# A change to a kernel

A Trainium2 kernel in Tile for eight cores. Each change is traced through the code before it is run; then its result is given, and at the end why.

## The inputs

From the reference program:

~~~python
D_MODEL = 1024
BATCH = 1
SEQ = 512
DEPTH = 4
N_MIXERS = 3
N_ATTN_LAYERS = (DEPTH + 2) // 3
N_CONV_LAYERS = (DEPTH + 1) // 3
N_POOL_LAYERS = DEPTH // 3
N_HEADS = 8
HEAD_DIM = D_MODEL // N_HEADS // 2
ROT_DIM = HEAD_DIM // 4
ROPE_THETA = 500000.0
Q_BLOCK = 128
LAMBDA_STD = 0.1
CONV_WIDTH = 31
POOL_WINDOWS = (2, 4, 8, 16)
N_POOL_GROUPS = len(POOL_WINDOWS)
POOL_GROUP = D_MODEL // N_POOL_GROUPS
D_FF = int(math.ceil(8 * D_MODEL / 3 / 256) * 256)
ALPHA = float((2 * DEPTH) ** 0.25)
BETA = float((8 * DEPTH) ** -0.25)
LN_EPS = 1e-5
kernel_name = 'hybrid_diffattn_conformer_pool_deepnorm'
_drawn_inputs = setup_float32
def setup_float32(seed: int = 0) -> dict:
    key = jax.random.key(0)
    ks = jax.random.split(key, 24)
    D = D_MODEL
    f32 = jnp.float32
    nrm = lambda k, shape, s: jax.random.normal(k, shape, f32) * s
    return {
        'x': nrm(ks[0], (BATCH, SEQ, D), 1.0),
        'attn_wqkv': nrm(ks[1], (N_ATTN_LAYERS, D, 3 * D), D ** -0.5),
        'attn_wo': nrm(ks[2], (N_ATTN_LAYERS, D, D), BETA * D ** -0.5),
        'attn_lambda': nrm(ks[3], (N_ATTN_LAYERS, 4, HEAD_DIM), LAMBDA_STD),
        'attn_subln_g': 1.0 + nrm(ks[4], (N_ATTN_LAYERS, 2 * HEAD_DIM), 0.02),
        'conv_pw1_w': nrm(ks[5], (N_CONV_LAYERS, D, 2 * D), D ** -0.5),
        'conv_pw1_b': nrm(ks[6], (N_CONV_LAYERS, 2 * D), 0.02),
        'conv_dw_w': nrm(ks[7], (N_CONV_LAYERS, CONV_WIDTH, D), CONV_WIDTH ** -0.5),
        'conv_dw_b': nrm(ks[8], (N_CONV_LAYERS, D), 0.02),
        'conv_ln_g': 1.0 + nrm(ks[9], (N_CONV_LAYERS, D), 0.02),
        'conv_ln_b': nrm(ks[10], (N_CONV_LAYERS, D), 0.02),
        'conv_pw2_w': nrm(ks[11], (N_CONV_LAYERS, D, D), BETA * D ** -0.5),
        'conv_pw2_b': nrm(ks[12], (N_CONV_LAYERS, D), 0.02),
        'pool_w': nrm(ks[13], (N_POOL_LAYERS, N_POOL_GROUPS, POOL_GROUP, POOL_GROUP), BETA * POOL_GROUP ** -0.5),
        'pool_b': nrm(ks[14], (N_POOL_LAYERS, D), 0.02),
        'pool_scale': 1.0 + nrm(ks[15], (N_POOL_LAYERS, D), 0.1),
        'ffn_w13': nrm(ks[16], (DEPTH, D, 2 * D_FF), D ** -0.5),
        'ffn_w2': nrm(ks[17], (DEPTH, D_FF, D), BETA * D_FF ** -0.5),
        'ln1_g': 1.0 + nrm(ks[18], (DEPTH, D), 0.02),
        'ln1_b': nrm(ks[19], (DEPTH, D), 0.02),
        'ln2_g': 1.0 + nrm(ks[20], (DEPTH, D), 0.02),
        'ln2_b': nrm(ks[21], (DEPTH, D), 0.02),
    }
def setup_float32(seed=0):
    import zlib
    import numpy as np
    out = dict(_drawn_inputs(seed))
    spreads = {}
    factors = {'attn_lambda': 5.94,
     'attn_subln_g': 22.256,
     'conv_pw1_b': 8.0,
     'conv_dw_b': 8.0,
     'conv_ln_g': 24.937,
     'conv_ln_b': 23.495,
     'conv_pw2_b': 4.548,
     'pool_b': 4.57,
     'pool_scale': 3.584}
    for name, (base, spread) in spreads.items():
        noise = np.random.default_rng([zlib.crc32(name.encode()), seed]).standard_normal(out[name].shape)
        drawn = base * np.exp(spread * noise) if base else spread * noise
        out[name] = __import__('jax').numpy.asarray(drawn.astype(out[name].dtype))
    for name, factor in factors.items():
        out[name] = (out[name] * factor).astype(out[name].dtype)
    return out
def setup_inputs():
    return {k: jnp.asarray(v).astype(jnp.bfloat16) for k, v in setup_float32(0).items()}
~~~

## The kernel

This version passes the check below. Parts that the changes do not touch are left out, as marked.

~~~python
import math
import numpy as np
import ml_dtypes
import concourse.bass as bass
from concourse import mybir
G8 = [list(range(8))]
BF = mybir.dt.bfloat16
F32 = mybir.dt.float32
ALU = mybir.AluOpType
ACTF = mybir.ActivationFunctionType
AX = mybir.AxisListType
ET = mybir.EngineType
D = 1024
S = 512
HC = 352
DEPTH = 4
NT = 4
ALPHA = float((2 * DEPTH) ** 0.25)
EPS = 1e-5
R8 = ("core_a", "core_b", "hbm")
R4 = ("core_a", "core_b")
MT = [(0, 128), (128, 128), (256, 96)]
SEM = 0.15
WQ = (5.5, 7.0, 8.4)
ACT_LOAD = 1.28
LATE = {}
PEC = 1.0 / 1950.0
# ... lines 28 to 40 left out
def _tables():
# ... lines 42 to 47 left out
    blk = ((qq[:, None] % 16 == qq[None, :] % 16) / 1024.0).astype(np.float32)
# ... lines 49 to 65 left out
    cf = np.concatenate([ident, blk, rope.reshape(128, NT * 32)], 1).astype(np.float32)
    return dict(cb=cb, cf=cf, pm=pm.astype(bf))
class Plan:
    def __init__(self, banks, late):
# ... lines 70 to 72 left out
        self.stage = {}
        self.late = late
        self.table = None
        self.last = 0.0
    def add(self, gen):
        g = [gen, None]
        self._next(g, None)
        self.gens.append(g)
    def _next(self, g, val):
        try:
            g[1] = g[0].send(val)
        except StopIteration:
            g[1] = None
    def release(self, kind, i, t):
# ... lines 87 to 93 stand in the diff
                    continue
                opts, ready, prio, bank, emit = it
                if callable(ready):
                    ready = ready()
                    if ready == math.inf:
                        continue
                bi, bt = None, 0.0
                if bank:
                    fr = self.banks[bank]
                    bi = min(range(len(fr)), key=lambda i: fr[i])
# ... lines 104 to 110 stand in the diff
                    if e == "A" and self.table is None:
                        dur += ACT_LOAD
                    elif tab and tab != self.table:
                        dur += ACT_LOAD
# ... lines 115 to 127 stand in the diff
            if e == "A":
                self.table = tab or self.table or "exp"
            if bank:
                self.banks[bank][bi] = math.inf
            res = None
            if not dry:
                res = emit(e, bi) if bank else emit(e)
            self._next(g, (end + (0.05 if e == "PE" else 0.0), bi, res))
def kernel(tc, ins, outs):
# ... lines 137 to 140 left out
    V, A, PE, POOL = nc.vector, nc.scalar, nc.tensor, nc.gpsimd
    NB = 7
    plan = Plan({"F": NB, "H": 1}, LATE)
    def cp(e, o, i):
        if e == "V":
            V.tensor_copy(o, i)
        elif e == "A":
            A.copy(o, i)
        else:
            POOL.tensor_copy(o, i)
# ... lines 151 to 153 left out
    ):
        bankF = [pp_.tile([128, 512], F32, name=f"bk{i}") for i in range(NB)]
        bankH = [pp_.tile([128, 1024], BF, name="bkh")]
        tiles = {}
        def T(name, shape, dtype):
            if name not in tiles:
                tiles[name] = wp.tile(shape, dtype, name=name)
            return tiles[name]
# ... lines 162 to 164 left out
        identf, blk = cf[:, 0:128], cf[:, 128:256]
# ... lines 166 to 170 left out
        wo = [T(f"wo{j}", [128, 1024], BF) for j in range(2)]
        w13 = [T(f"w13_{l}", [128, 8, 2, HC], BF) for l in range(4)]
        w2 = [T(f"w2_{l}", [128, 3, 1024], BF) for l in range(4)]
# ... lines 174 to 176 left out
        rows = T("rows", [38, 128], BF)
# ... lines 178 to 180 left out
        pls = T("pls", [128, 128], BF)
        pm = T("pm", [128, 3, 128], BF)
        XT = [T(f"XT{t}", [128, 8, 128], BF) for t in range(NT)]
        RB = [T(f"RB{t}", [128, 8, 128], BF) for t in range(NT)]
        PR = [T(f"PR{t}", [128, 128], BF) for t in range(NT)]
        FIN = [XT[t][:].rearrange("f q p -> f (q p)") for t in range(NT)]
        STR = [T(f"STR{t}", [128, 8, 2], F32) for t in range(NT)]
        kT = [T(f"kT{j}", [128, 512], BF) for j in range(2)]
        vS = [T(f"vS{j}", [128, NT, 128], BF) for j in range(2)]
# ... lines 190 to 198 stand in the diff
        last_pe = [None]
        def mm(o, lhsT, rhs, start, stop, **kw):
            last_pe[0] = PE.matmul(o, lhsT, rhs, start=start, stop=stop, **kw)
        def tr(o, i, idn=None):
            last_pe[0] = PE.transpose(o, i, ident if idn is None else idn)
        SY, SC = nc.sync, nc.scalar
        SC.dma_start(out=cb[:], in_=tabs["cb"][:])
        SY.dma_start(out=xin[0][:], in_=ins["x"][0, 0:128, :])
        wqsrc = [ins["attn_wqkv"][j].rearrange("(t p) (s h c) -> p t s h c", p=128, s=3, h=8) for j in range(2)]
# ... lines 208 to 218 left out
        PD.dma_start(out=rows[36:38], in_=ins["attn_subln_g"][:])
        PD.dma_start(out=rows[0:31], in_=ins["conv_dw_w"][0])
        PD.dma_start(out=rows[31:32], in_=ins["conv_dw_b"][:])
# ... lines 222 to 224 left out
        for i, nm in enumerate(("ln1_g", "ln1_b", "ln2_g", "ln2_b")):
# ... lines 226 to 261 left out
        def weights():
            at = 11.0
            for dur, gap, fn in pieces():
                def emit(e, fn=fn):
# ... lines 266 to 275 left out
        nlam = T("nlam", [128, 2], F32)
        sg = T("sg", [128, 2], F32)
# ... lines 278 to 280 left out
        dwb, cg, cbeta, b1a = (rowsT[:, c:c + 1] for c in (31, 32, 33, 34))
        avail = {}
        def need(r, *names):
            return lambda: max([r] + [avail.get(n, math.inf) for n in names])
        def setup():
# ... lines 286 to 289 left out
            def e1(e):
                for j in range(2):
                    V.tensor_tensor(out=lprod[:, j], in0=lv[:, j, :, 0, :], in1=lv[:, j, :, 1, :], op=ALU.mult)
                V.tensor_reduce(out=lsum[:], in_=lprod[:], axis=AX.X, op=ALU.add)
                A.activation(lexp[:], lsum[:], ACTF.Exp)
                for j, i in ((0, 0), (1, 3)):
                    li = 0.8 - 0.6 * math.exp(-0.3 * i)
                    V.tensor_scalar(out=nlam[:, j:j + 1], in0=lexp[:, j, 1:2], scalar1=lexp[:, j, 0:1], scalar2=-li, op0=ALU.subtract, op1=ALU.add)
            end, _, _ = yield ([("V", 1.5)], 11.5, 0, None, e1)
            avail["nlam"] = end + SEM
            def e2(e, b):
                tr(bankH[0][:, 0:38], rows[:], ident[0:38, 0:38])
            end, b, _ = yield ([("PE", 0.14)], 10.0, 0, "H", e2)
            def e3(e):
                V.tensor_copy(rowsT[:], bankH[0][:, 0:38])
                V.tensor_scalar(out=hbg[:], in0=rowsT[:, 35:36], scalar1=0.5, scalar2=None, op0=ALU.mult)
                for j, i in ((0, 0), (1, 3)):
                    li = 0.8 - 0.6 * math.exp(-0.3 * i)
                    V.tensor_scalar(out=sg[:, j:j + 1], in0=rowsT[:, 36 + j:37 + j], scalar1=1.0 - li, scalar2=None, op0=ALU.mult)
# ... lines 309 to 316 left out
        def diags():
            for k in range(31):
                def e7(e, k=k):
# ... lines 320 to 324 left out
        def norms():
            for i in (0, 1, 4, 2, 3):
                n = 512 if i < 4 else 128
                rdy = (16.0, 34.0, 70.0, 105.0, 36.0)[i]
                def e4(e, bi, i=i, n=n):
                    mm(bankF[bi][:, 0:n], spread, lnr[:, 4 * i:4 * i + n // 128].rearrange("q l f -> q (l f)"), True, True)
                end, b, _ = yield ([("PE", n * PEC)], rdy, 3, "F", e4)
                def e5(e, b=b, i=i, n=n):
# ... lines 333 to 338 left out
        with tc.collective(replica_groups=G8, shared_outs=[t[:] for t in allb], sems=68) as cx:
            sems = list(cx.sems)
            def xfer(dst, src, ready, dma, **kw):
                def e1(e):
                    s = sems.pop(0)
                    inc = cx.remote_dma_broadcast_einops(dst, src, remote_sem=s, **kw)
                    cx.wait_inc(s, inc, acquire=[dst])
                end, _, _ = yield ([("P", 0.08)], ready + SEM, 0, None, e1)
                end, _, _ = yield ([("DMA", dma)], end + 0.4, 0, None, lambda e: None)
                return end + 0.4
            def to_xt(src, t, ready):
                def e1(e, b):
                    tr(bankH[b][:, 0:128], src)
                end, b, _ = yield ([("PE", 0.07)], ready + SEM, 0, "H", e1)
                sx = T(f"sx{t}", [128, 128], BF)
                def e2(e):
                    cp(e, sx[:], bankH[b][:, 0:128])
                end, _, _ = yield ([("V", 0.13), ("A", 0.16)], end + SEM, 0, None, e2)
                plan.release("H", b, end)
                return (yield from xfer(XT[t][:], sx[:].rearrange("f (q p) -> f q p", q=8), end, 0.73,
                                        repeat="R f q p -> S f q (R p)"))
            def first_xt(t):
                rdy = (3.2, 9.8, 11.0, 11.8)[t]
                def e1(e, b):
                    for k in range(8):
                        tr(bankH[b][:, k * 128:(k + 1) * 128], xin[t][:, k * 128:(k + 1) * 128])
                end, b, _ = yield ([("PE", 8 * 0.07)], rdy, 0, "H", e1)
                def e2(e):
                    V.tensor_copy(XT[t][:, 0:4].rearrange("f q p -> f (q p)"), bankH[b][:, 0:512])
                def e3(e):
                    A.copy(XT[t][:, 4:8].rearrange("f q p -> f (q p)"), bankH[b][:, 512:1024])
                end, _, _ = yield ([("V", 0.33)], end + SEM, 0, None, e2)
# ... lines 371 to 377 stand in the diff
                bs = []
                for hf in range(2):
                    def e1(e, b, hf=hf):
                        for m in range(nk):
                            mm(bankF[b][:], lhs(m), w_of(m)[:, hf * 512:(hf + 1) * 512], m == 0, m == nk - 1)
                    end, b, _ = yield ([("PE", nk * 512 * PEC)], ready + SEM, 1, "F", e1)
                    bs.append((end, b))
# ... lines 385 to 392 stand in the diff
            def add_up(t, ready):
                rb = RB[t]
                t1 = T(f"t1_{t}", [128, 4, 128], BF)
                t2 = T(f"t2_{t}", [128, 2, 128], BF)
                def e1(e):
                    V.tensor_tensor(out=t1[:], in0=rb[:, 0:4], in1=rb[:, 4:8], op=ALU.add)
                end, _, _ = yield ([("V", 0.34)], ready, 0, None, e1)
                def e2(e):
                    V.tensor_tensor(out=t2[:], in0=t1[:, 0:2], in1=t1[:, 2:4], op=ALU.add)
                end, _, _ = yield ([("V", 0.2)], end + 0.06, 0, None, e2)
                return end, [t2[:, 0], t2[:, 1]]
            def layer_norm(t, l, ready, terms, G, B, extra=None):
                lns = [f"ln{l}"]
                st = T(f"st{t}", [128, 2], F32)
                z = T(f"z{t}", [128, 128], F32)
                cur, sc = xb[t], ALPHA
                seq = ([extra] if extra is not None else []) + terms
                for i, tm in enumerate(seq):
                    last = i == len(seq) - 1
                    o = z if last else T(f"z{i}_{t}", [128, 128], F32)
                    def e1(e, o=o, cur=cur, sc=sc, tm=tm, last=last):
                        V.scalar_tensor_tensor(out=o[:], in0=cur, scalar=sc, in1=tm, op0=ALU.mult, op1=ALU.add,
                                               accum_out=st[:, 0:1] if last else None)
                    end, _, _ = yield ([("V", 0.2)], need(ready + 0.06, *(["ln4"] if tm is extra else [])), 0, None, e1)
                    ready = end
                    cur, sc = o[:], 1.0
                def e2(e):
                    sq = T(f"sq{t}", [128, 128], BF)
                    A.activation(sq[:], z[:], ACTF.Square, accum_out=st[:, 1:2])
                end, _, _ = yield ([("A", 0.29)], ready + SEM, 0, None, e2)
# ... lines 423 to 440 stand in the diff
                end7, _, _ = yield ([("V", 0.27)], need(end5, *lns), 0, None, e7)
                plan.release("F", b, end7)
                def e8(e):
                    V.scalar_tensor_tensor(out=xb[t], in0=y[:], scalar=rs[:], in1=B, op0=ALU.mult, op1=ALU.add)
                end, _, _ = yield ([("V", 0.27)], max(end6, end7) + SEM, 0, None, e8)
                return end
# ... lines 447 to 476 stand in the diff
                for sidx in range(3):
                    def e1(e, b=None, sidx=sidx):
                        if sidx == 0:
                            qkb[0] = b
                        for k in range(8):
                            mm(bankF[qkb[0]][:, sidx * 128:(sidx + 1) * 128], XT[t][:, k, :], wqkv[j][:, k, sidx, :], k == 0, k == 7)
                    end, b, _ = yield ([("PE", 1024 * PEC)], max(ready, WQ[sidx] if j == 0 else 0.0), 1, "F" if sidx == 0 else None, e1)
                    if sidx == 0:
# ... lines 485 to 490 left out
                def e2(e):
                    A.copy(qk[:, :, 16:64], pv[:, :, 16:64])
                    A.copy(vS[j][:, t, :], bankF[b][:, 256:384])
                enda, _, _ = yield ([("A", 0.37)], end + SEM, 0, None, e2)
                def e3(e):
                    V.tensor_tensor(out=m1[:], in0=pv[:, :, 0:16], in1=rope[:, t, 0:16].unsqueeze(1).to_broadcast([128, 4, 16]), op=ALU.mult)
                    V.tensor_tensor(out=mr[:, :, 0:8], in0=pv[:, :, 8:16], in1=rope[:, t, 16:24].unsqueeze(1).to_broadcast([128, 4, 8]), op=ALU.mult)
                    V.tensor_tensor(out=mr[:, :, 8:16], in0=pv[:, :, 0:8], in1=rope[:, t, 24:32].unsqueeze(1).to_broadcast([128, 4, 8]), op=ALU.mult)
                    V.tensor_tensor(out=qk[:, :, 0:16], in0=m1[:], in1=mr[:], op=ALU.add)
                endv, _, _ = yield ([("V", 0.6)], end + SEM, 0, None, e3)
                plan.release("F", b, max(enda, endv))
                def e4(e, b):
                    qf = qk[:].rearrange("p g d -> p (g d)")
                    tr(bankH[b][:, 0:128], qf[:, 0:128])
                    tr(bankH[b][:, 128:256], qf[:, 128:256])
# ... lines 506 to 517 stand in the diff
                for m in range(2):
                    r = slice(64 * m, 64 * m + 64)
                    def e6(e, b, m=m, r=r):
                        mm(bankF[b][:, t * 128:nk], ident, maskb, True, False, skip_group_check=True)
                        mm(bankF[b][:, t * 128:nk], qT[r], kT[j][r, t * 128:nk], False, True, skip_group_check=True)
                        if t:
                            mm(bankF[b][:, 0:t * 128], qT[r], kT[j][r, 0:t * 128], True, True, skip_group_check=True)
                    end, b, _ = yield ([("PE", (nk + 128) * PEC)], end + SEM if m == 0 else end, 0, "F", e6)
                    sb.append((end, b))
                ends = []
# ... lines 528 to 549 stand in the diff
                        mm(o, pp[:, 0, kb * 128:(kb + 1) * 128], ident, True, False)
                        mm(o, pp[:, 1, kb * 128:(kb + 1) * 128], dg[:], False, True)
                end, b, _ = yield ([("PE", 2 * nk * PEC)], end + SEM, 0, "F", e10)
                aT = T(f"aT{t % 2}", [128, 4, 128], BF)
                def e11(e):
                    cp(e, aT[:, 0:t + 1].rearrange("p a b -> p (a b)"), bankF[b][:, 0:nk])
                end, _, _ = yield ([("V", 0.1 + nk / 960), ("A", 0.1 + nk / 1200)], end + SEM, 0, None, e11)
# ... lines 557 to 617 stand in the diff
                    def e5(e, b=None, ks=ks):
                        if b is not None:
# ... lines 620 to 627 stand in the diff
                    A.activation(c2[:, 1], bankF[b][:, 0:128], ACTF.Square, bias=dwb)
                end, _, _ = yield ([("A", 0.5)], end + SEM, 0, None, e6)
# ... lines 630 to 636 stand in the diff
                    cp(e, st[:], bankF[b][:, 0:2])
                end, _, _ = yield ([("V", 0.13), ("A", 0.1)], end + SEM, 0, None, e8)
# ... lines 639 to 674 stand in the diff
                end, _, _ = yield ([("A", 0.39, "silu")], end + SEM, 0, None, e14)
                return (yield from project(t, end, lambda m: ac[:], lambda m: pw2, 1))
            xw_done = {}
            def pool(t, ready):
                xs = T(f"xs{t}", [128, 2, 128], BF)
                xw = T(f"xw{t}", [128, 128], BF)
                def e1(e):
                    V.tensor_copy(xs[:], XT[t][:, bass.ds((pid // 2) * 2, 2), :])
                end, _, _ = yield ([("V", 0.25)], ready, 0, None, e1)
                def e2(e, b):
                    for h in range(2):
                        mm(bankF[b][:, 0:128], xs[:, h], plw[:, h], h == 0, h == 1)
                end, b, _ = yield ([("PE", 0.14)], end + SEM, 0, "F", e2)
                def e3(e):
                    cp(e, xw[:], bankF[b][:, 0:128])
                end, _, _ = yield ([("V", 0.2), ("A", 0.18)], end + SEM, 0, None, e3)
                plan.release("F", b, end)
                xw_done[t] = end
                def e4(e, b):
                    mm(bankF[b][:, 0:128], pm[:, 1 if t else 0], xw[:], True, t == 0)
                    if t:
                        mm(bankF[b][:, 0:128], pm[:, 2], tiles[f"xw{t - 1}"][:], False, True)
# ... lines 697 to 699 left out
                def e5(e):
# ... lines 701 to 706 left out
            def chunk(t):
                end = yield from first_xt(t)
                for l in range(4):
# ... lines 710 to 729 left out
                    else:
                        end = yield from xfer(FIN[t], xb[t], end, 0.73, repeat="R (q p) f -> S (R p) (q f)", sizes={"q": 8, "p": 16})
                        def e1(e):
                            SY.dma_start(out=out[0, t * 128:(t + 1) * 128, :], in_=FIN[t])
# ... lines 734 to 742 left out
~~~

## The check

Each version is built for the chip and then run in the instruction-level simulator with its race detector on. The run must end, and the outputs must be finite and agree with the reference within bounds. A version can fail by a data race, a semaphore race, a deadlock, NaN or inf, wrong values, a read of memory that it has not written, or a refusal by the build. The simulator fills memory that was never written with NaN and refuses most reads of bytes that still belong to an earlier tile. Tile gives a tile its slot at its first write; tiles of one tag take their slots in the order in which the code first writes them, while other ready work may be reordered; a deadlock over slots is found when the kernel is built.

## Change 1, to the kernel above

~~~diff
--- before.py
+++ after.py
@@ -87,7 +87,7 @@
         self.banks[kind][i] = t + SEM
     def run(self, dry=False):
         while True:
-            best = None
+            cand = []
             for n, g in enumerate(self.gens):
                 it = g[1]
                 if it is None:
@@ -104,7 +104,7 @@
                     bt = fr[bi]
                     if bt == math.inf:
                         continue
-                off = self.late.get((n, self.stage.get(n, 0)), 0.0)
+                best = None
                 for opt in opts:
                     e, dur = opt[0], opt[1]
                     tab = opt[2] if len(opt) > 2 else None
@@ -115,13 +115,18 @@
                     st = max(self.free.get(e, 0.0), ready, bt)
                     if e == "PE" and st < 16.0:
                         dur *= 1.6
-                    key = (st + off + (0 if len(opts) == 1 else dur * 0.5), prio, ready, n)
-                    if best is None or key < best[0]:
-                        best = (key, g, e, st, dur, bank, bi, emit, tab)
-            if best is None:
+                    c = (st + (0 if len(opts) == 1 else dur * 0.5), st, e, dur, tab)
+                    if best is None or c < best:
+                        best = c
+                late = self.late.get((n, self.stage.get(n, 0)), 0.0)
+                cand.append((best, (prio + late, ready, n), g, bank, bi, emit))
+            if not cand:
                 assert all(g[1] is None for g in self.gens), "plan is stuck"
                 return
-            _, g, e, st, dur, bank, bi, emit, tab = best
+            first = min(cand, key=lambda c: (c[0][1], c[1]))
+            lim = first[0][1] + self.late.get("window", 0.0)
+            same = [c for c in cand if c[0][2] == first[0][2] and c[0][1] <= lim]
+            (_, st, e, dur, tab), (_, _, n), g, bank, bi, emit = min(same, key=lambda c: c[1])
             end = st + dur
             self.free[e] = end
             self.last = max(self.last, end)
@@ -190,9 +195,11 @@
         hcv = T("hcv", [128, 30 + 512], BF)
         diag = T("diag", [128, 31, 128], BF)
         ones_b = T("ones_b", [128, 1], BF)
+        avg_b = T("avg_b", [128, 1], BF)
         ones_f = T("ones_f", [128, 128], F32)
         mhalf = T("mhalf", [128, 1], F32)
         V.memset(ones_b[:], 1.0)
+        V.memset(avg_b[:], 1.0 / D)
         V.memset(ones_f[:], 1.0)
         V.memset(mhalf[:], -0.5)
         V.memset(hcv[:, 0:30], 0.0)
@@ -371,7 +378,7 @@
                 end2, _, _ = yield ([("A", 0.48)], end - 0.33, 0, None, e3)
                 plan.release("H", b, max(end, end2))
                 return max(end, end2)
-            def project(t, ready, lhs, w_of, nk):
+            def project(t, ready, lhs, w_of, nk, scale=None, sready=0.0):
                 sb = T(f"sb{t}", [128, 8, 128], BF)
                 sbf = sb[:].rearrange("p q f -> p (q f)")
                 done = []
@@ -385,8 +392,13 @@
                 for hf in range(2):
                     end, b = bs[hf]
                     def e2(e, b=b, hf=hf):
-                        cp(e, sbf[:, hf * 512:(hf + 1) * 512], bankF[b][:])
-                    end, _, _ = yield ([("V", 0.6), ("A", 0.5)], end + SEM, 0, None, e2)
+                        if scale is None:
+                            cp(e, sbf[:, hf * 512:(hf + 1) * 512], bankF[b][:])
+                        elif e == "V":
+                            V.tensor_scalar(out=sbf[:, hf * 512:(hf + 1) * 512], in0=bankF[b][:], scalar1=scale, scalar2=None, op0=ALU.mult)
+                        else:
+                            A.mul(sbf[:, hf * 512:(hf + 1) * 512], bankF[b][:], scale)
+                    end, _, _ = yield ([("V", 0.6), ("A", 0.48)], max(end, sready) + SEM, 0, None, e2)
                     plan.release("F", b, end)
                     done.append(end)
                 return (yield from xfer(RB[t][:], sb[:], max(done), 0.73, rearrange="R (S p) q f -> S (q p) R f"))
@@ -423,18 +435,15 @@
                 def e3(e, b):
                     mm(bankF[b][:, 0:2], blk, st[:], True, True)
                 end, b, _ = yield ([("PE", 0.1)], end + SEM, 0, "F", e3)
-                m2 = T(f"m2_{t}", [128, 1], F32)
                 v = T(f"v_{t}", [128, 1], F32)
                 rs = T(f"rs_{t}", [128, 1], F32)
                 y = T(f"y_{t}", [128, 128], F32)
-                def e4(e):
-                    A.activation(m2[:], bankF[b][:, 0:1], ACTF.Square)
-                end4, _, _ = yield ([("A", 0.06)], end + SEM, 0, None, e4)
                 def e5(e):
-                    V.tensor_scalar(out=v[:], in0=bankF[b][:, 1:2], scalar1=m2[:], scalar2=EPS, op0=ALU.subtract, op1=ALU.add)
-                end5, _, _ = yield ([("V", 0.13)], end4 + SEM, 0, None, e5)
+                    V.scalar_tensor_tensor(out=v[:], in0=bankF[b][:, 0:1], scalar=bankF[b][:, 0:1], in1=bankF[b][:, 1:2],
+                                           op0=ALU.mult, op1=ALU.subtract, reverse1=True)
+                end5, _, _ = yield ([("V", 0.13)], end + SEM, 0, None, e5)
                 def e6(e):
-                    POOL.tensor_tensor(out=rs[:], in0=v[:], in1=mhalf[:], op=ALU.pow)
+                    POOL.tensor_scalar(out=rs[:], in0=v[:], scalar1=EPS, scalar2=-0.5, op0=ALU.add, op1=ALU.pow)
                 end6, _, _ = yield ([("P", 0.5)], end5 + SEM, 0, None, e6)
                 def e7(e):
                     V.scalar_tensor_tensor(out=y[:], in0=z[:], scalar=bankF[b][:, 0:1], in1=G, op0=ALU.subtract, op1=ALU.mult)
@@ -447,30 +456,62 @@
             def ffn(t, l, ready):
                 hid = T(f"hid{t}", [128, 3, 128], BF)
                 sl = T(f"sl{t}", [128, 3, 128], BF)
-                b2 = []
-                for s in range(2):
-                    for mi, (c0, cn) in enumerate(MT):
-                        def e1(e, b=None, s=s, mi=mi, c0=c0, cn=cn):
-                            bk = bankF[b if mi == 0 else b2[s]]
-                            for k in range(8):
-                                mm(bk[0:cn, mi * 128:(mi + 1) * 128], w13[l][:, k, s, c0:c0 + cn], XT[t][:, k, :], k == 0, k == 7)
-                        end, b, _ = yield ([("PE", 1024 * PEC)], ready, 1, "F" if mi == 0 else None, e1)
+                sb = T(f"sb{t}", [128, 8, 128], BF)
+                sbf = sb[:].rearrange("p q f -> p (q f)")
+                bk = [None, None]
+                pk = [None, None]
+                def up(s, mi):
+                    c0, cn = MT[mi]
+                    def e1(e, b=None):
                         if mi == 0:
-                            b2.append(b)
-                    if s == 0:
-                        endg = end
-                bg, bu = b2
-                def e2(e):
-                    A.activation(sl[:, 0:2], bankF[bg][:, 0:256].rearrange("p (m c) -> p m c", m=2), ACTF.Silu)
-                    A.activation(sl[0:96, 2], bankF[bg][0:96, 256:384], ACTF.Silu)
-                ends, _, _ = yield ([("A", 0.42, "silu")], endg + SEM, 0, None, e2)
-                plan.release("F", bg, ends)
-                def e3(e):
-                    V.tensor_tensor(out=hid[:, 0:2], in0=sl[:, 0:2], in1=bankF[bu][:, 0:256].rearrange("p (m c) -> p m c", m=2), op=ALU.mult)
-                    V.tensor_tensor(out=hid[0:96, 2], in0=sl[0:96, 2], in1=bankF[bu][0:96, 256:384], op=ALU.mult)
-                endh, _, _ = yield ([("V", 0.54)], max(end, ends) + SEM, 0, None, e3)
-                plan.release("F", bu, endh)
-                return (yield from project(t, endh, lambda m: hid[0:MT[m][1], m], lambda m: w2[l][0:MT[m][1], m], 3))
+                            bk[s] = b
+                        for k in range(8):
+                            mm(bankF[bk[s]][0:cn, mi * 128:(mi + 1) * 128], w13[l][:, k, s, c0:c0 + cn], XT[t][:, k, :], k == 0, k == 7)
+                    end, b, _ = yield ([("PE", 1024 * PEC)], ready, 1, "F" if mi == 0 else None, e1)
+                    if mi == 0:
+                        pk[s] = b
+                    return end
+                def act(mi, end):
+                    cn = MT[mi][1]
+                    def e2(e):
+                        A.activation(sl[0:cn, mi], bankF[bk[0]][0:cn, mi * 128:(mi + 1) * 128], ACTF.Silu)
+                    end, _, _ = yield ([("A", 0.16, "silu")], end + SEM, 0, None, e2)
+                    return end
+                def mul(mi, end):
+                    cn = MT[mi][1]
+                    def e3(e):
+                        V.tensor_tensor(out=hid[0:cn, mi], in0=sl[0:cn, mi], in1=bankF[bk[1]][0:cn, mi * 128:(mi + 1) * 128], op=ALU.mult)
+                    end, _, _ = yield ([("V", 0.2)], end + SEM, 0, None, e3)
+                    return end
+                def down(hf, ms, end):
+                    def e1(e):
+                        for m in ms:
+                            cn = MT[m][1]
+                            mm(bankF[bk[hf]][:], hid[0:cn, m], w2[l][0:cn, m, hf * 512:(hf + 1) * 512], m == 0, m == 2)
+                    end, _, _ = yield ([("PE", len(ms) * 512 * PEC)], end + SEM, 1, None, e1)
+                    return end
+                def out_(hf, end):
+                    def e2(e):
+                        cp(e, sbf[:, hf * 512:(hf + 1) * 512], bankF[bk[hf]][:])
+                    end, _, _ = yield ([("V", 0.6), ("A", 0.48)], end + SEM, 0, None, e2)
+                    plan.release("F", pk[hf], end)
+                    return end
+                hd = []
+                g = yield from up(0, 0)
+                for mi in range(3):
+                    u = yield from up(1, mi)
+                    a = yield from act(mi, g)
+                    if mi < 2:
+                        g = yield from up(0, mi + 1)
+                        hd.append((yield from mul(mi, max(a, u))))
+                d = yield from down(0, (0,), max(hd[0], a))
+                hd.append((yield from mul(2, max(a, u))))
+                d = yield from down(0, (1,), hd[1])
+                d = yield from down(0, (2,), hd[2])
+                d1 = yield from down(1, (0, 1, 2), hd[2])
+                o0 = yield from out_(0, d)
+                o1 = yield from out_(1, d1)
+                return (yield from xfer(RB[t][:], sb[:], max(o0, o1), 0.73, rearrange="R (S p) q f -> S (q p) R f"))
             def attention(t, j, ready):
                 nk = (t + 1) * 128
                 qkb = [None]
@@ -506,12 +547,14 @@
                 end, b, _ = yield ([("PE", 0.14)], max(enda, endv) + SEM, 0, "H", e4)
                 qT = T(f"qT{t}", [128, 128], BF)
                 def e5(e):
-                    cp(e, qT[:], bankH[b][:, 0:128])
+                    if e == "V":
+                        V.tensor_scalar(out=qT[:], in0=bankH[b][:, 0:128], scalar1=0.125, scalar2=None, op0=ALU.mult)
+                    else:
+                        A.mul(qT[:], bankH[b][:, 0:128], 0.125)
                     cp(e, kT[j][:, t * 128:nk], bankH[b][:, 128:256])
                 end, _, _ = yield ([("V", 0.26), ("A", 0.32)], end + SEM, 0, None, e5)
                 plan.release("H", b, end)
                 pp = T(f"pp{t % 2}", [128, 2, 512], BF)
-                mx = T(f"mx{t}", [128, 2], F32)
                 nm = T(f"nm{t}", [128, 2], F32)
                 sm = T(f"sm{t}", [128, 2], F32)
                 sb = []
@@ -528,22 +571,24 @@
                 for m in range(2):
                     end, b = sb[m]
                     def e7(e, b=b, m=m):
-                        V.reduce_max(mx[:, m:m + 1], bankF[b][:, 0:nk], axis=AX.X)
-                        V.tensor_scalar(out=nm[:, m:m + 1], in0=mx[:, m:m + 1], scalar1=-0.125, scalar2=None, op0=ALU.mult)
-                    end, _, _ = yield ([("V", 0.13 + 0.13 + nk / 960)], end + SEM, 0, None, e7)
+                        V.reduce_max(nm[:, m:m + 1], bankF[b][:, 0:nk], axis=AX.X, negate=True)
+                    end, _, _ = yield ([("V", 0.07 + nk / 960)], end + SEM, 0, None, e7)
                     def e8(e, b=b, m=m):
-                        A.activation(pp[:, m, 0:nk], bankF[b][:, 0:nk], ACTF.Exp, bias=nm[:, m:m + 1], scale=0.125, accum_out=sm[:, m:m + 1])
+                        A.activation(pp[:, m, 0:nk], bankF[b][:, 0:nk], ACTF.Exp, bias=nm[:, m:m + 1], scale=1.0, accum_out=sm[:, m:m + 1])
                     end, _, _ = yield ([("A", 0.24 + nk / 1200, "exp")], end + SEM, 0, None, e8)
                     plan.release("F", b, end)
                     ends.append(end)
-                rc = T(f"rc{t}", [128, 2], F32)
+                rc = T(f"rc{t}", [128, 1], F32)
                 c1 = T(f"c1_{t}", [128, 1], F32)
+                es = T(f"es{t}", [128, 1], F32)
                 dg = T(f"dg{t}", [128, 128], BF)
                 def e9(e):
-                    V.reciprocal(rc[:], sm[:])
-                    V.scalar_tensor_tensor(out=c1[:], in0=sm[:, 0:1], scalar=rc[:, 1:2], in1=nlam[:, j:j + 1], op0=ALU.mult, op1=ALU.mult)
+                    V.reciprocal(rc[:], sm[:, 1:2])
+                    V.scalar_tensor_tensor(out=c1[:], in0=sm[:, 0:1], scalar=rc[:], in1=nlam[:, j:j + 1], op0=ALU.mult, op1=ALU.mult)
                     V.tensor_scalar(out=dg[:], in0=ident, scalar1=c1[:], scalar2=None, op0=ALU.mult)
-                end, _, _ = yield ([("V", 0.6)], need(max(ends) + SEM, "nlam"), 0, None, e9)
+                    V.tensor_scalar(out=es[:], in0=sm[:, 0:1], scalar1=sm[:, 0:1], scalar2=EPS, op0=ALU.mult, op1=ALU.mult)
+                end, _, _ = yield ([("V", 0.66)], need(max(ends) + SEM, "nlam"), 0, None, e9)
+                end -= 0.1
                 def e10(e, b):
                     for kb in range(t + 1):
                         o = bankF[b][:, kb * 128:(kb + 1) * 128]
@@ -557,61 +602,54 @@
                 plan.release("F", b, end)
                 def e12(e, b):
                     for kb in range(t + 1):
-                        mm(bankF[b][:, 0:128], aT[:, kb], vS[j][:, kb, :], kb == 0, kb == t)
+                        mm(bankF[b][:, 0:128], vS[j][:, kb, :], aT[:, kb], kb == 0, kb == t)
                 end, b, _ = yield ([("PE", nk * PEC)], end + SEM, 0, "F", e12)
-                ssq = T(f"ssq{t}", [128, 1], F32)
                 v = T(f"v_{t}", [128, 1], F32)
                 rs = T(f"rs_{t}", [128, 1], F32)
-                on = T(f"on{t}", [128, 128], BF)
+                oT = T(f"oT{t}", [128, 128], BF)
+                sq = T(f"sq{t}", [128, 128], BF)
+                def e18(e):
+                    V.tensor_scalar(out=oT[:], in0=bankF[b][:, 0:128], scalar1=sg[:, j:j + 1], scalar2=None, op0=ALU.mult)
+                endo, _, _ = yield ([("V", 0.26)], need(end + SEM, "rows"), 0, None, e18)
                 def e13(e):
-                    sq = T(f"sq{t}", [128, 128], BF)
-                    A.activation(sq[:], bankF[b][:, 0:128], ACTF.Square, scale=rc[:, 0:1], accum_out=ssq[:])
-                end, _, _ = yield ([("A", 0.34)], end + SEM, 0, None, e13)
-                def e14(e):
-                    V.tensor_scalar(out=v[:], in0=ssq[:], scalar1=1.0 / 128, scalar2=EPS, op0=ALU.mult, op1=ALU.add)
-                end, _, _ = yield ([("V", 0.1)], end + SEM, 0, None, e14)
+                    A.activation(sq[:], bankF[b][:, 0:128], ACTF.Square)
+                ends_, _, _ = yield ([("A", 0.16)], end + SEM, 0, None, e13)
+                plan.release("F", b, max(ends_, endo))
+                def e14(e, b):
+                    mm(bankF[b][:, 0:1], sq[:], ones_b[:], True, True)
+                end, b, _ = yield ([("PE", 0.06)], ends_ + SEM, 0, "F", e14)
                 def e15(e):
-                    POOL.tensor_tensor(out=rs[:], in0=v[:], in1=mhalf[:], op=ALU.pow)
-                end, _, _ = yield ([("P", 0.5)], end + SEM, 0, None, e15)
+                    V.tensor_scalar(out=v[:], in0=bankF[b][:, 0:1], scalar1=1.0 / 128, scalar2=es[:], op0=ALU.mult, op1=ALU.add)
+                end, _, _ = yield ([("V", 0.13)], end + SEM, 0, None, e15)
+                plan.release("F", b, end)
                 def e16(e):
-                    V.tensor_scalar(out=on[:], in0=bankF[b][:, 0:128], scalar1=rc[:, 0:1], scalar2=rs[:], op0=ALU.mult, op1=ALU.mult)
-                end, _, _ = yield ([("V", 0.32)], end + SEM, 0, None, e16)
-                plan.release("F", b, end)
-                def e17(e, b):
-                    tr(bankH[b][:, 0:128], on[:])
-                end, b, _ = yield ([("PE", 0.07)], end + SEM, 0, "H", e17)
-                oT = T(f"oT{t}", [128, 128], BF)
-                def e18(e):
-                    if e == "V":
-                        V.tensor_scalar(out=oT[:], in0=bankH[b][:, 0:128], scalar1=sg[:, j:j + 1], scalar2=None, op0=ALU.mult)
-                    else:
-                        A.mul(oT[:], bankH[b][:, 0:128], sg[:, j:j + 1])
-                end, _, _ = yield ([("V", 0.19), ("A", 0.25)], need(end + SEM, "rows"), 0, None, e18)
-                plan.release("H", b, end)
-                return (yield from project(t, end, lambda m: oT[:], lambda m: wo[j], 1))
+                    POOL.tensor_scalar(out=rs[:], in0=v[:], scalar1=-0.5, scalar2=None, op0=ALU.pow)
+                end, _, _ = yield ([("P", 0.5)], end + SEM, 0, None, e16)
+                return (yield from project(t, endo, lambda m: oT[:], lambda m: wo[j], 1, scale=rs[:], sready=end))
             def conv(t, ready):
                 bb = [None]
-                for s in range(2):
+                for s in (1, 0):
                     def e1(e, b=None, s=s):
-                        if s == 0:
+                        if s:
                             bb[0] = b
                         for k in range(8):
                             mm(bankF[bb[0]][:, s * 128:(s + 1) * 128], pw1[:, k, s, :], XT[t][:, k, :], k == 0, k == 7)
-                    end, _, _ = yield ([("PE", 1024 * PEC)], ready, 1, "F" if s == 0 else None, e1)
-                b = bb[0]
+                    end, b_, _ = yield ([("PE", 1024 * PEC)], ready, 1, "F" if s else None, e1)
+                    if s:
+                        b, endg = b_, end
                 th = T(f"th{t}", [128, 128], F32)
-                a1 = T(f"a1_{t}", [128, 128], F32)
+                t1 = T(f"th1_{t}", [128, 128], F32)
                 def e2(e):
                     A.activation(th[:], bankF[b][:, 128:256], ACTF.Tanh, bias=hbg[:], scale=0.5)
-                enda, _, _ = yield ([("A", 0.2)], need(end + SEM, "rows"), 0, None, e2)
+                enda, _, _ = yield ([("A", 0.25)], need(endg + SEM, "rows"), 0, None, e2)
                 def e3(e):
-                    V.tensor_scalar(out=a1[:], in0=bankF[b][:, 0:128], scalar1=b1a, scalar2=None, op0=ALU.add)
-                endv, _, _ = yield ([("V", 0.25)], end + SEM, 0, None, e3)
-                plan.release("F", b, max(enda, endv))
+                    POOL.tensor_scalar(out=t1[:], in0=th[:], scalar1=1.0, scalar2=None, op0=ALU.add)
+                endv, _, _ = yield ([("P", 0.4)], enda + SEM, 0, None, e3)
                 o0 = 30 + t * 128
                 def e4(e):
-                    V.scalar_tensor_tensor(out=hcv[:, o0:o0 + 128], in0=th[:], scalar=1.0, in1=a1[:], op0=ALU.add, op1=ALU.mult)
-                end, _, _ = yield ([("V", 0.2)], max(enda, endv) + SEM, 0, None, e4)
+                    V.scalar_tensor_tensor(out=hcv[:, o0:o0 + 128], in0=bankF[b][:, 0:128], scalar=b1a, in1=t1[:], op0=ALU.add, op1=ALU.mult)
+                end, _, _ = yield ([("V", 0.26)], max(end, endv) + SEM, 0, None, e4)
+                plan.release("F", b, end)
                 r0 = need(end + SEM, "diag")
                 for c in range(4):
                     ks = range(c * 8, min(31, c * 8 + 8))
@@ -620,8 +658,9 @@
                             bb[0] = b
                         for k in ks:
                             mm(bankF[bb[0]][:, 0:128], diag[:, k], hcv[:, t * 128 + k:t * 128 + k + 128], k == 0, k == 30)
-                    end, _, _ = yield ([("PE", len(ks) * 128 * PEC)], r0, 1, "F" if c == 0 else None, e5)
-                b = bb[0]
+                    end, b_, _ = yield ([("PE", len(ks) * 128 * PEC)], r0, 1, "F" if c == 0 else None, e5)
+                    if c == 0:
+                        b = b_
                 c2 = T(f"c2_{t}", [128, 2, 128], BF)
                 def e6(e):
                     A.activation(c2[:, 0], bankF[b][:, 0:128], ACTF.Identity, bias=dwb)
@@ -630,7 +669,7 @@
                 plan.release("F", b, end)
                 def e7(e, b):
                     for s in range(2):
-                        mm(bankF[b][:, s:s + 1], c2[:, s], ones_b[:], True, True)
+                        mm(bankF[b][:, s:s + 1], c2[:, s], avg_b[:], True, True)
                 end, b, _ = yield ([("PE", 0.08)], end + SEM, 0, "F", e7)
                 st = T(f"cst{t}", [128, 2], F32)
                 def e8(e):
@@ -639,36 +678,38 @@
                 plan.release("F", b, end)
                 end = yield from xfer(STR[t][:], st[:], end, 0.05, repeat="R p f -> S p R f")
                 tot = T(f"tot{t}", [128, 2], F32)
-                mu = T(f"mu{t}", [128, 1], F32)
-                m2 = T(f"m2_{t}", [128, 1], F32)
                 v = T(f"v_{t}", [128, 1], F32)
                 rs = T(f"rs_{t}", [128, 1], F32)
-                nmr = T(f"nmr{t}", [128, 1], F32)
                 dd = T(f"dd{t}", [128, 2, 128], F32)
+                cd = T(f"cd{t}", [128, 128], F32)
+                ac = T(f"ac{t}", [128, 128], BF)
+                y = T(f"y_{t}", [128, 128], F32)
                 def e9(e):
                     V.tensor_reduce(out=tot[:], in_=STR[t][:].rearrange("p r f -> p f r"), axis=AX.X, op=ALU.add)
-                    V.tensor_scalar(out=mu[:], in0=tot[:, 0:1], scalar1=1.0 / D, scalar2=None, op0=ALU.mult)
-                    V.scalar_tensor_tensor(out=m2[:], in0=mu[:], scalar=mu[:], in1=mu[:], op0=ALU.mult, op1=ALU.bypass) if False else V.tensor_tensor(out=m2[:], in0=mu[:], in1=mu[:], op=ALU.mult)
-                    V.scalar_tensor_tensor(out=v[:], in0=tot[:, 1:2], scalar=1.0 / D, in1=m2[:], op0=ALU.mult, op1=ALU.subtract)
-                    V.tensor_scalar(out=v[:], in0=v[:], scalar1=EPS, scalar2=None, op0=ALU.add)
-                end, _, _ = yield ([("V", 0.87)], end, 0, None, e9)
+                    V.scalar_tensor_tensor(out=v[:], in0=tot[:, 0:1], scalar=tot[:, 0:1], in1=tot[:, 1:2],
+                                           op0=ALU.mult, op1=ALU.subtract, reverse1=True)
+                end, _, _ = yield ([("V", 0.28)], end, 0, None, e9)
+                def e9b(e):
+                    V.tensor_scalar(out=dd[:, 0], in0=identf, scalar1=tot[:, 0:1], scalar2=None, op0=ALU.mult)
+                endm, _, _ = yield ([("V", 0.2)], end, 0, None, e9b)
                 def e10(e):
-                    POOL.tensor_tensor(out=rs[:], in0=v[:], in1=mhalf[:], op=ALU.pow)
-                end, _, _ = yield ([("P", 0.5)], end + SEM, 0, None, e10)
+                    POOL.tensor_scalar(out=rs[:], in0=v[:], scalar1=EPS, scalar2=-0.5, op0=ALU.add, op1=ALU.pow)
+                endp, _, _ = yield ([("P", 0.5)], end + SEM, 0, None, e10)
+                def e12(e, b):
+                    mm(bankF[b][:, 0:128], ones_f[:], dd[:, 0], True, True)
+                end, b, _ = yield ([("PE", 512 * PEC)], endm + SEM, 0, "F", e12)
+                def e13(e):
+                    V.tensor_tensor(out=cd[:], in0=c2[:, 0], in1=bankF[b][:, 0:128], op=ALU.subtract)
+                endc, _, _ = yield ([("V", 0.2)], end + SEM, 0, None, e13)
                 def e11(e):
-                    V.scalar_tensor_tensor(out=nmr[:], in0=mu[:], scalar=-1.0, in1=rs[:], op0=ALU.mult, op1=ALU.mult)
-                    V.tensor_scalar(out=dd[:, 0], in0=identf, scalar1=rs[:], scalar2=None, op0=ALU.mult)
-                    V.tensor_scalar(out=dd[:, 1], in0=identf, scalar1=nmr[:], scalar2=None, op0=ALU.mult)
-                end, _, _ = yield ([("V", 0.46)], end + SEM, 0, None, e11)
-                def e12(e, b):
-                    mm(bankF[b][:, 0:256], ones_f[:], dd[:].rearrange("p a b -> p (a b)"), True, True)
-                end, b, _ = yield ([("PE", 1024 * PEC)], end + SEM, 0, "F", e12)
-                y = T(f"y_{t}", [128, 128], F32)
-                ac = T(f"ac{t}", [128, 128], BF)
-                def e13(e):
-                    V.tensor_tensor(out=y[:], in0=c2[:, 0], in1=bankF[b][:, 0:128], op=ALU.mult)
-                    V.tensor_tensor(out=y[:], in0=y[:], in1=bankF[b][:, 128:256], op=ALU.add)
-                end, _, _ = yield ([("V", 0.5)], end + SEM, 0, None, e13)
+                    V.tensor_scalar(out=dd[:, 1], in0=identf, scalar1=rs[:], scalar2=None, op0=ALU.mult)
+                end, _, _ = yield ([("V", 0.2)], endp + SEM, 0, None, e11)
+                def e12b(e):
+                    mm(bankF[b][:, 128:256], ones_f[:], dd[:, 1], True, True)
+                end, _, _ = yield ([("PE", 512 * PEC)], end + SEM, 0, None, e12b)
+                def e13b(e):
+                    V.tensor_tensor(out=y[:], in0=cd[:], in1=bankF[b][:, 128:256], op=ALU.mult)
+                end, _, _ = yield ([("V", 0.2)], max(end, endc) + SEM, 0, None, e13b)
                 plan.release("F", b, end)
                 def e14(e):
                     A.activation(ac[:], y[:], ACTF.Silu, bias=cbeta, scale=cg)
~~~

### Trace

1. The hunks, in order.
- `Plan.run`: candidates collect in `cand`. The earliest start picks an engine, then `prio + late` decides within a window. This touches emission order only.
- Setup: adds `avg_b`, [128,1] bf16, set to 1/1024.
- `project`: optional per-partition `scale` on evacuation of two F banks.
- `layer_norm`: `m2` and its ScalarE square are removed. `v` now comes from one `scalar_tensor_tensor` over bank columns 0:1 and 1:2. `EPS` moves to the Pool op.
- `ffn`: per-slice up, act, mul; the down projection reuses the gate and up banks.
- `attention`: 0.125 moves into `qT`, the max is negated, the PV output is transposed, and the norm is deferred to `project`.
- `conv`: order of `s` reversed, Pool add, averages via `avg_b`, mean and rstd broadcasts separated.

2. Scheduler: can the new selection compare unlike values or lose an item? `c = (cost, st, e, dur, tab)`. Two options of one item name different engines, so comparison never reaches `tab`. `cand` is keyed by `(prio + late, ready, n)` with `n` unique. `ready` is already a number, because the callable is resolved earlier and infinity is skipped. With `LATE = {}` the window is 0, so `same` always holds `first`. `n` is unpacked again from the winner. The stage-update lines are partly unseen.

3. Can banks run out? Seven F banks serve four chunks. The new `ffn` holds `bk[0]` while asking for `bk[1]`, then asks for no further bank until `out_` releases both. Chunks that wait hold at most one each: four held leaves three free, and an owner of two proceeds. Attention's score pair has the same shape. `conv` keeps one bank until `e4` and releases it before requesting the depthwise bank. No cycle forms.

4. `ffn` by hand. `up(0,0)` fills bank g columns 0:128; `up(1,0)` fills bank u 0:128; `act(0)` reads g; `up(0,1)` writes g 128:256; `mul(0)` reads u. Next come `up(1,1)`, `act(1)`, `up(0,2)`, `mul(1)`, `up(1,2)`, `act(2)`. Then `down(0,(0,))` overwrites all 512 columns of g. All three gate reads were emitted before it, so the write-after-read edges exist. `mul(2)` reads u and `sl`, not g. `down(1,(0,1,2))` overwrites u after `mul(2)`.

5. Do the accumulation flags survive? Each `up` closes its eight-matmul group before another opens in that bank. The PSUM page of the Trainium skill says `first_mm` clears bits over the bank and quadrants, not data, so finished columns stay readable. `down(0)` starts at m=0, and m=1 and m=2 add to it; nothing else enters g meanwhile. Slice 2 uses partitions 0:96 of `hid`, `sl` and `w2`, all written. `pk` carries the bank number for release, and both copies of it agree.

6. Attention scores: 0.125 is a power of two, so the bf16 `qT` stays exact relative to the unscaled value. `nm = -max`, `scale=1.0`, giving exp(s/8 - max). The mask is now unscaled and therefore stronger, and its constant is unseen. A larger negative finite mask still gives zero. `reduce_max` with `negate` writes `nm[:, m:m+1]` before `e8` reads it.

7. The deferred norm. The PV result is s0·o. The old factor was (1/s0)·(Σo²/128 + EPS)^-0.5. The new one is (Σ(s0·o)²/128 + EPS·s0²)^-0.5, which is equal. `es` is written in `e9`, before `e15`. `mm(..., vS, aT)` gives [d, token], so `sg` per partition fits d. `mm(sq, ones_b)` gives [token,1], and `project` has tokens on partitions, so `scale=rs` fits. `oT` and `sq` are both read from bank b before its release and before `b` is rebound. VectorE and ScalarE share that bank, and tracked accesses within it are serialised.

8. Conv: `s=1` takes the bank and `s=0` reuses it through `bb[0]`. `t1 = th + 1` reads and writes SBUF only, so Pool is legal. `e4` has one PSUM input and `t1` in SBUF. `avg_b` gives per-core sums over 1024; `tot` after eight ranks is mean and mean square. `v = tot1 - tot0²` reads only SBUF. Ones times diag(mu) gives mu per token column, `cd` subtracts it, and ones times diag(rs) scales it. `e12b` with start clears bits only, so columns 0:128 remain. `e13` and `e13b` each read one PSUM operand. The name `th1_{t}` is distinct from `t1_{t}` in `add_up`.

9. Cross-core exchange: `ffn` replaces `project`'s transfer by one identical transfer, so the count of semaphores drawn is unchanged. After `ffn`, a peer overwrites `XT[t]` only after receiving this core's `RB` part, which depends on the `up` matmuls. Emission is deterministic, so `sems.pop(0)` matches on every core.

10. `layer_norm` `e5`: `in0=bankF[b][:, 0:1], scalar=bankF[b][:, 0:1], in1=bankF[b][:, 1:2]`. Is every operand legal? `bankF` is a PSUM tile. The scalar is a pointer and does not count. But `in0` and `in1` are both tensor inputs in PSUM. The Trainium skill's PSUM page allows a VectorE instruction at most one tensor input from PSUM; with two, the second is read as zeros without an error. The old code had `m2` in SBUF as its scalar and one PSUM tensor, so the limit was met. No other printed instruction has two.

11. What follows if it gets past the build? With `in1` as zeros, reversed subtraction gives v = -mean². Pool then computes (EPS - mean²)^-0.5. A row mean over 1024 values of spread near 2 is about 0.05, so mean² is about 2e-3, above 1e-5. The base is negative and the power is NaN. The algebra alone, E[z²] - mean², would be right if both operands were really read. It runs in every layer of every chunk.

12. Weighing. Scheduling, bank reuse, attention algebra and conv all close. The one open fault is `e5`, which breaks an operand rule on every schedule. A build that holds the operands to the rule refuses it first. Hardware-like zeros would give NaN instead, and a simulator that reads both operands would let it pass. The forecast is a refusal at build time over the two PSUM tensor inputs, with moderate confidence.

Verdict before the run: the build refuses it (chance of passing: 42 in 100).

### Result

The version was refused by the build.

~~~text
AssertionError: tensor_scalar on nc.gpsimd: op0=pow and op1=bypass must each be one of bypass, add, subtract, mult, max, min, is_equal, is_gt, is_ge, is_le, is_lt, the Pool engine's TENSOR_SCALAR op set (neuron-cc: NCC_IXCG966 "Instruction engine check failed (Pool)"; a bit-vector op pair is a Vector-engine-only form there, NCC_IBIR766). not_equal and the bit-vector ops run on nc.vector.tensor_scalar; divide, pow, mod and abs_max on neither engine's tensor_scalar
~~~

## Trying a fix

The message names `tensor_scalar` on `nc.gpsimd` with `op0=pow` and `op1=bypass`; Pool's set for that form has no `pow`. That pair is attention's `e16`, where change 1 replaced `POOL.tensor_tensor(..., in1=mhalf[:], op=ALU.pow)`. The same slip stands as `op1=ALU.pow` in `layer_norm`'s `e6` and conv's `e10`. All three powers must return to the tensor form. In the latter two, `EPS` must then enter on VectorE: first mean² - `EPS`, then the mean square minus that. Attention already carries its term in `es`. Step 10's separate fault lies in the line being rewritten: `e5` reads two PSUM tensors. Putting mean² - `EPS` into SBUF leaves one PSUM tensor per instruction and still spares the ScalarE square that the change removed.

~~~diff
--- before.py
+++ after.py
@@ -440,9 +440,10 @@
                 y = T(f"y_{t}", [128, 128], F32)
                 def e5(e):
-                    V.scalar_tensor_tensor(out=v[:], in0=bankF[b][:, 0:1], scalar=bankF[b][:, 0:1], in1=bankF[b][:, 1:2],
-                                           op0=ALU.mult, op1=ALU.subtract, reverse1=True)
-                end5, _, _ = yield ([("V", 0.13)], end + SEM, 0, None, e5)
+                    m2 = T(f"m2_{t}", [128, 1], F32)
+                    V.tensor_scalar(out=m2[:], in0=bankF[b][:, 0:1], scalar1=bankF[b][:, 0:1], scalar2=EPS, op0=ALU.mult, op1=ALU.subtract)
+                    V.tensor_scalar(out=v[:], in0=bankF[b][:, 1:2], scalar1=m2[:], scalar2=None, op0=ALU.subtract)
+                end5, _, _ = yield ([("V", 0.26)], end + SEM, 0, None, e5)
                 def e6(e):
-                    POOL.tensor_scalar(out=rs[:], in0=v[:], scalar1=EPS, scalar2=-0.5, op0=ALU.add, op1=ALU.pow)
+                    POOL.tensor_tensor(out=rs[:], in0=v[:], in1=mhalf[:], op=ALU.pow)
                 end6, _, _ = yield ([("P", 0.5)], end5 + SEM, 0, None, e6)
                 def e7(e):
@@ -624,5 +625,5 @@
                 plan.release("F", b, end)
                 def e16(e):
-                    POOL.tensor_scalar(out=rs[:], in0=v[:], scalar1=-0.5, scalar2=None, op0=ALU.pow)
+                    POOL.tensor_tensor(out=rs[:], in0=v[:], in1=mhalf[:], op=ALU.pow)
                 end, _, _ = yield ([("P", 0.5)], end + SEM, 0, None, e16)
                 return (yield from project(t, endo, lambda m: oT[:], lambda m: wo[j], 1, scale=rs[:], sready=end))
@@ -687,12 +688,12 @@
                 def e9(e):
                     V.tensor_reduce(out=tot[:], in_=STR[t][:].rearrange("p r f -> p f r"), axis=AX.X, op=ALU.add)
-                    V.scalar_tensor_tensor(out=v[:], in0=tot[:, 0:1], scalar=tot[:, 0:1], in1=tot[:, 1:2],
-                                           op0=ALU.mult, op1=ALU.subtract, reverse1=True)
-                end, _, _ = yield ([("V", 0.28)], end, 0, None, e9)
+                    V.tensor_scalar(out=v[:], in0=tot[:, 0:1], scalar1=tot[:, 0:1], scalar2=EPS, op0=ALU.mult, op1=ALU.subtract)
+                    V.tensor_tensor(out=v[:], in0=tot[:, 1:2], in1=v[:], op=ALU.subtract)
+                end, _, _ = yield ([("V", 0.38)], end, 0, None, e9)
                 def e9b(e):
                     V.tensor_scalar(out=dd[:, 0], in0=identf, scalar1=tot[:, 0:1], scalar2=None, op0=ALU.mult)
                 endm, _, _ = yield ([("V", 0.2)], end, 0, None, e9b)
                 def e10(e):
-                    POOL.tensor_scalar(out=rs[:], in0=v[:], scalar1=EPS, scalar2=-0.5, op0=ALU.add, op1=ALU.pow)
+                    POOL.tensor_tensor(out=rs[:], in0=v[:], in1=mhalf[:], op=ALU.pow)
                 endp, _, _ = yield ([("P", 0.5)], end + SEM, 0, None, e10)
                 def e12(e, b):
~~~

All three powers use the form that the passing kernel used, and both variances equal mean square minus mean² plus `EPS`. No printed VectorE instruction then reads two PSUM tensors. The new cost is one 4-byte-per-partition tile, `m2_{t}`, per chunk, which the passing kernel also held. The changed plan durations move the emission order. The refusal stopped the build early, so a fault in the new `ffn`, conv or cross-core order could still show, which keeps the chance below certainty. Chance of passing: 77 in 100.

The patched version passed the check.

The pass confirms the version with all three hunks together; no hunk was tested alone, and the patched version was not run on a chip. The patch cures the fault. It gives up Pool's fused `EPS` addition and the single variance instruction in `e5` and `e9`; each now takes two on VectorE. "`EPS` must then enter on VectorE" is false: the message lists `add` in Pool's set, so a separate Pool add could supply it.

## Why change 1 failed

The deciding rule is the build's operator set for Pool's TENSOR_SCALAR, which the message prints. Before the change, `in1=mhalf[:]` made each power a Pool `tensor_tensor`, a form outside that rule, and `EPS` was added by VectorE in `layer_norm`'s `e5` and conv's `e9`. In `layer_norm`, `m2` in SBUF also kept the PSUM tensor inputs of `e5` at one.

On a chip. The build refuses this version, so no program exists and nothing reaches a chip.

The trace in hindsight. The verdict of a refusal held, but not its cause: step 10 decided on two PSUM inputs in `layer_norm`'s `e5`, while the build stopped at a Pool `pow`. Step 12 is false: "The one open fault is `e5`". Three more faults stood open, in `e16`, `e6` and `e10`. Its claim that attention algebra and conv close passes over two of them: step 7 went through `es`, `e15` and `scale=rs` and never tested the operator of `e16`, and step 8 never looked at the operators of `e10`. Step 11 used the `pow` of `e6` as if Pool could run it. Step 8 took "reads and writes SBUF only" as enough for Pool; `e3` there is legal because `add` is also in the set. The runs leave unsettled what the check would have made of `e5`: the patched version puts mean² - `EPS` into `m2` in SBUF first, so one PSUM tensor is left per instruction. Step 1 is false in "This touches emission order only": the new `run` also picks the engine and the bank that `emit(e, bi)` receives, though neither decided this result. Step 6 left the mask constant unseen.

To carry over. When a change turns a Pool `tensor_tensor` into `tensor_scalar`, check each operator against the op set of the new instruction; `pow` passes in the first form here and is refused in the second.
